# A change to a kernel

A Trainium2 kernel in raw Bass. Each change is traced through the code before it is run; then its result is given, and at the end why.

## The inputs

From the reference program:

~~~python
D_MODEL = 1024
BATCH = 1
SEQ = 256
DEPTH = 1
MIX_WIDTH = D_MODEL
HEAD_DIM = 64
ATTN_WIDTH = MIX_WIDTH // 2
N_ATTN_HEADS = ATTN_WIDTH // HEAD_DIM
CONV_WIDTH = MIX_WIDTH - ATTN_WIDTH
CONV_GROUPS = 8
CONV_KERNEL = 31
MOBA_BLOCK = 256
MOBA_TOPK = 3
Q_CHUNK = 32
N_BUCKETS = 32
MAX_DISTANCE = 1024
FFN_HIDDEN = 2816
FFN_CONV = 3
EPS = 1e-6
NEG = -1e30
kernel_name = "hymba_moba_conformer_convffn_adaln"
_drawn_inputs = setup_inputs
def setup_inputs(seed: int = 0) -> dict:
    key = jax.random.key(seed)
    ks = jax.random.split(key, 20)
    D, F = D_MODEL, FFN_HIDDEN
    n_in = 3 * ATTN_WIDTH + 2 * CONV_WIDTH
    nrm = jax.random.normal
    f32 = jnp.float32
    return {
        "x": nrm(ks[0], (BATCH, SEQ, D), f32),
        "c": nrm(ks[1], (BATCH, D), f32),
        "rel_bias": 0.5 * nrm(ks[2], (N_ATTN_HEADS, N_BUCKETS), f32),
        "ada_w": 0.5 * D ** -0.5 * nrm(ks[3], (DEPTH, D, 6 * D), f32),
        "ada_b": 0.02 * nrm(ks[4], (DEPTH, 6 * D), f32),
        "norm1_g": 1.0 + 0.05 * nrm(ks[5], (DEPTH, D), f32),
        "w_in": D ** -0.5 * nrm(ks[6], (DEPTH, D, n_in), f32),
        "q_norm_g": 1.0 + 0.05 * nrm(ks[7], (DEPTH, HEAD_DIM), f32),
        "k_norm_g": 1.0 + 0.05 * nrm(ks[8], (DEPTH, HEAD_DIM), f32),
        "conv_dw_w": CONV_KERNEL ** -0.5 * nrm(ks[9], (DEPTH, CONV_KERNEL, CONV_WIDTH), f32),
        "conv_dw_b": 0.02 * nrm(ks[10], (DEPTH, CONV_WIDTH), f32),
        "conv_norm_g": 1.0 + 0.05 * nrm(ks[11], (DEPTH, CONV_WIDTH), f32),
        "conv_norm_b": 0.02 * nrm(ks[12], (DEPTH, CONV_WIDTH), f32),
        "w_out": MIX_WIDTH ** -0.5 * nrm(ks[13], (DEPTH, MIX_WIDTH, D), f32),
        "norm2_g": 1.0 + 0.05 * nrm(ks[14], (DEPTH, D), f32),
        "w_up": D ** -0.5 * nrm(ks[15], (DEPTH, D, 2 * F), f32),
        "ffn_dw_w": FFN_CONV ** -0.5 * nrm(ks[16], (DEPTH, FFN_CONV, 2 * F), f32),
        "ffn_dw_b": 0.02 * nrm(ks[17], (DEPTH, 2 * F), f32),
        "w_down": F ** -0.5 * nrm(ks[18], (DEPTH, F, D), f32),
    }
def setup_inputs(seed=0):
    import zlib
    import numpy as np
    out = dict(_drawn_inputs(seed))
    spreads = {}
    factors = {'rel_bias': 2.933,
     'ada_b': 2.775,
     'norm1_g': 6.585,
     'q_norm_g': 8.0,
     'k_norm_g': 8.0,
     'conv_dw_b': 8.0,
     'conv_norm_g': 7.189,
     'conv_norm_b': 29.733,
     'norm2_g': 3.757,
     'ffn_dw_b': 8.0}
    for name, (base, spread) in spreads.items():
        noise = np.random.default_rng([zlib.crc32(name.encode()), seed]).standard_normal(out[name].shape)
        drawn = base * np.exp(spread * noise) if base else spread * noise
        out[name] = __import__('jax').numpy.asarray(drawn.astype(out[name].dtype))
    for name, factor in factors.items():
        out[name] = (out[name] * factor).astype(out[name].dtype)
    return out
~~~

## The kernel

This version passes the check below. Parts that the changes do not touch are left out, as marked.

~~~python
import math
from contextlib import ExitStack
import numpy as np
import concourse.bass as bass
from concourse import mybir
D_MODEL, SEQ = 1024, 256
HEADS, HEAD_DIM = 8, 64
CONV_TAPS, FFN_TAPS = 31, 3
FFN_HIDDEN = 2816
N_BUCKETS, MAX_DISTANCE = 32, 1024
EPS, NEG = 1e-6, -1e30
P = 128
KT = D_MODEL // P
ST = SEQ // P
CT = D_MODEL // 2 // P
FT = FFN_HIDDEN // P
SLOT = 2048
ADA_GROUPS = [(0, 1, 2, 3), (4, 5, 10, 11), (6, 7, 8, 9)]
UP_DOWN = [("up", 0), ("up", 1)]
for _i in range(FT // 2):
# ... lines 21 to 28 stand in the diff
          ("ada", 3), ("ada", 4), ("ada", 5), ("ada", 6), ("ada", 7), ("conv", 2)]
_ada = KT
for _s in [("conv", j) for j in range(FIRST, CT)] + [("qk", j) for j in range(CT)] + [("v", 0), ("v", 1)]:
    if _s not in STREAM:
        STREAM.append(_s)
    for _ in range(ADA_AFTER.get(_s, 0)):
        STREAM.append(("ada", _ada))
# ... lines 36 to 42 stand in the diff
RAW, PARTS = 6, 3
PIECE = SLOT // 4
COLS = {}
_at = 0
for _name, _n in [("c", KT), ("norm1_g", KT), ("norm2_g", KT), ("sh1_b", KT), ("sc1_b", KT), ("sh2_b", KT),
                  ("sc2_b", KT), ("conv_w", CT * CONV_TAPS), ("conv_b", CT), ("gn_g", CT), ("gn_b", CT),
                  ("ffn_w", 2 * FT * FFN_TAPS), ("ffn_b", 2 * FT), ("q_g", 1), ("k_g", 1)]:
    COLS[_name] = (_at, _n)
    _at += _n
# ... lines 52 to 58 stand in the diff
    nf = np.maximum(d, 1).astype(np.float32)
    large = exact + (np.log(nf / np.float32(exact)) / np.float32(math.log(MAX_DISTANCE / exact))
# ... lines 61 to 63 left out
def hymba_layer(nc, stream, x_t, x_rows, cols_in, ada_b_gates, rel_bias, out):
# ... lines 65 to 68 left out
    with ctx:
        def sb(name, shape, dt=f32):
            return ctx.enter_context(nc.sbuf_tensor(name, shape, dt))
        def sem(name):
            return ctx.enter_context(nc.semaphore(name))
        bank = [ctx.enter_context(nc.psum_tensor(f"bank{i}", [P, 512], f32)) for i in range(8)]
# ... lines 75 to 78 left out
        xmod = sb("xmod", [P, KT, SEQ])
        act_hi = sb("act_hi", [P, KT, SEQ], f32r)
        act_lo = sb("act_lo", [P, KT, SEQ], f32r)
        xr = sb("xr", [P, ST, D_MODEL])
        gate = sb("gate", [P, 2, D_MODEL])
        cols = sb("cols", [P, N_COLS])
        silu_c = sb("silu_c", [P, KT])
        gates_b = sb("gates_b", [P, 512])
        mod_rows = sb("mod_rows", [P, 512])
        scale = sb("scale", [P, 2, KT])
# ... lines 89 to 91 left out
        ident = sb("ident", [P, P])
        ones = sb("ones", [P, P])
        half_mean = sb("half_mean", [P, P])
        to_group = sb("to_group", [P, 8, 16])
        from_group = sb("from_group", [16, 8, P])
        pick = sb("pick", [P, 1])
        table = sb("table", [HEADS, N_BUCKETS])
        bias_rows = sb("bias_rows", [HEADS, 384])
        bias = sb("bias", [P, HEADS, SEQ])
        glu_gate = sb("glu_gate", [P, 2, SEQ])
        glu = sb("glu", [P, CT, SEQ + CONV_TAPS - 1])
        conv = sb("conv", [P, CT, SEQ])
        gn_stat = sb("gn_stat", [P, ST * 8])
# ... lines 105 to 111 stand in the diff
        q_gain = sb("q_gain", [P, 1])
        v = gate[:, 1, :].rearrange("p (t n) -> p t n", t=ST)
        prob = sb("prob", [P, 3, 384])
        prob_t = sb("prob_t", [P, 2, 384])
        peak = sb("peak", [P, 2 * HEADS])
        npeak = sb("npeak", [P, 2 * HEADS])
        total = sb("total", [P, 2 * HEADS])
        rtotal = sb("rtotal", [P, 2 * HEADS])
# ... lines 120 to 133 left out
        raw_ready = [sem(f"raw_ready{i}") for i in range(RAW)]
        cols_ready, xt_left, xt_right, xr_ready = (sem(s) for s in ("cols_ready", "xt_left", "xt_right", "xr_ready"))
        gates_b_ready, table_ready = sem("gates_b_ready"), sem("table_ready")
        rows_filled, rows_stored, bias_ready = sem("rows_filled"), sem("rows_stored"), sem("bias_ready")
        norm1_copied, norm1_turned, norm1_read, norm1_scale = (
            sem(s) for s in ("norm1_copied", "norm1_turned", "norm1_read", "norm1_scale"))
        pool_step, ones_ready, consts_ready = sem("pool_step"), sem("ones_ready"), sem("consts_ready")
        ada_used, w_used = sem("ada_used"), sem("w_used")
        hi_piece, lo_piece = sem("hi_piece"), sem("lo_piece")
# ... lines 143 to 149 stand in the diff
        sig_ready, glu_ready = sem("sig_ready"), sem("glu_ready")
        tap = sem("tap")
        qk_raw, qk_sq_ready, qk_ssq, qk_std, qk_inverted, qk_turned, qk_rs, qk_bc, qk_normed = (
            sem(s) for s in ("qk_raw", "qk_sq_ready", "qk_ssq", "qk_std", "qk_inverted", "qk_turned", "qk_rs", "qk_bc", "qk_normed"))
        v_ready, rinv_ready, xhat_ready, mixed = sem("v_ready"), sem("rinv_ready"), sem("xhat_ready"), sem("mixed")
        scores, biased, peaked, exped, inverted, normed, turned, turned_copied, attended, att_hi, att_lo = (
            sem(s) for s in ("scores", "biased", "peaked", "exped", "inverted", "normed", "turned", "turned_copied",
                             "attended", "att_hi", "att_lo"))
        gn_mean, gn_centred, gn_sq, gn_ssq, gn_std, gn_inverted, gn_turned, gn_rs, gn_bc, gn_scaled, gn_silu, mix_hi, mix_lo = (
            sem(s) for s in ("gn_mean", "gn_centred", "gn_sq", "gn_ssq", "gn_std", "gn_inverted", "gn_turned", "gn_rs", "gn_bc", "gn_scaled",
# ... lines 160 to 165 left out
        out_part, out_ready, out_left, stored = sem("out_part"), sem("out_ready"), sem("out_left"), sem("stored")
        def col(name, i=0):
            a, _ = COLS[name]
# ... lines 169 to 172 left out
        def slot(kind, i):
            return raw[:, AT[kind, i] % RAW, :]
        def arrived(eng, kind, i):
            n = AT[kind, i]
            eng.wait_ge(raw_ready[n % RAW], 16 * (n // RAW + 1))
# ... lines 178 to 190 stand in the diff
            sp.dma_start(xt[:, 0:KT // 2, :], x_t[:, 0:KT // 2, :]).then_inc(xt_left, 16)
            sp.dma_start(xt[:, KT // 2:, :], x_t[:, KT // 2:, :]).then_inc(xt_right, 16)
            sp.dma_start(cols[:, :], cols_in).then_inc(cols_ready, 16)
            for n, (kind, i) in enumerate(STREAM):
                if n >= RAW:
                    k0, i0 = STREAM[n - RAW]
                    if k0 == "ada":
                        sp.wait_ge(ada_used, i0 + 1)
                    else:
                        sp.wait_ge(lo_done, SP_AT[k0, i0] + 1)
                sp.dma_start(raw[:, n % RAW, :], stream[n]).then_inc(raw_ready[n % RAW], 16)
                if (kind, i) == ("v", 1):
# ... lines 203 to 209 stand in the diff
            for i in range(2 * ST - 1):
                sp.wait_ge(out_ready, i + 1)
# ... lines 212 to 216 left out
        def _(pool):
# ... lines 218 to 247 left out
            def fill_rows(some):
                for b, lo, hi in some:
                    n = hi - lo + 1
                    nc.gpsimd.tensor_copy(bias_rows[:, P - 1 + lo:P + hi],
                                          table[:, b:b + 1].to_broadcast([HEADS, n])).then_inc(rows_filled, 1)
            for k in range(POOL_LOWS):
# ... lines 254 to 257 left out
                nc.gpsimd.tensor_tensor(act_lo[:, k, :], xmod[:, k, :], act_hi[:, k, :].bitcast(f32),
                                        ALU.subtract).then_inc(xn_lo_pool, 1)
            fill_rows(buckets[27:])
# ... lines 261 to 267 stand in the diff
            for t in range(ST):
                pool.wait_ge(x2_part, 2 * t + 1)
                nc.gpsimd.tensor_tensor(xr[:, t, 0:512], xr[:, t, 0:512], tmp[:, 2 * t, :], ALU.add).then_inc(x2_left, 1)
            for k in range(1, KT, 2):
                pool.wait_ge(xn2_hi, k + 1)
                nc.gpsimd.tensor_tensor(act_lo[:, k, :], xt[:, k, :], act_hi[:, k, :].bitcast(f32),
                                        ALU.subtract).then_inc(xn2_lo_pool, 1)
            pool.wait_ge(out_part, 2 * ST)
# ... lines 276 to 278 left out
        def _(act):
            def split_hi(m):
                if m >= len(SPLIT):
                    return
                arrived(act, *SPLIT[m])
                if m >= PARTS:
                    act.wait_ge(w_used, m - PARTS + 1)
                nc.scalar.activation(w_hi[:, m % PARTS, :], slot(*SPLIT[m]), ACT.Copy).then_inc(hi_done, 1)
# ... lines 287 to 326 left out
            def qk_raw_out(j):
                act.wait_ge(w_used, SP_AT["qk", j] + 1)
                nc.scalar.activation(qk[:, j, :], bank[j % 2][:, :], ACT.Copy).then_inc(qk_raw, 1)
                if j >= 2:
                    act.wait_ge(qk_ssq, j - 1)
                nc.scalar.activation(qk_sq[:, j % 2, :], bank[j % 2][:, :], ACT.Square).then_inc(qk_sq_ready, 1)
            def after(m):
                kind, i = SPLIT[m]
                if kind == "conv":
                    conv_gate(i)
# ... lines 337 to 342 stand in the diff
            for m in range(SP_AT["v", 1] + 1):
                if m >= 1:
                    after(m - 1)
                if 1 <= m <= SP_AT["v", 1] - 2:
                    split_hi(m + 2)
            def exps(h):
                for t, (a, b, _) in enumerate(ROWS):
# ... lines 350 to 353 left out
            def turn_copy(h):
# ... lines 355 to 357 left out
                nc.scalar.activation(prob_t[:, h % 2, :], bank[2][:, 0:384], ACT.Copy).then_inc(turned_copied, 1)
            def att_hi_part(j):
                act.wait_ge(attended, 2 * j + 2)
# ... lines 361 to 368 stand in the diff
                    nc.scalar.activation(xmod[:, CT + j, :], conv[:, j, :], ACT.Silu, bias=col("gn_b", j)).then_inc(gn_silu, 1)
            nc.scalar.activation(half2[:, 0:1], eps[:, :], ACT.Exp)
            act.wait_ge(w_used, SP_AT["v", 1] + 1)
            for t in range(ST):
                nc.scalar.activation(v[:, t, :], bank[4 + t][:, :], ACT.Copy).then_inc(v_ready, 1)
            exps(0)
            for h in range(HEADS):
                if h % 2 == 0 and h >= 2:
                    att_hi_part(h // 2 - 1)
                if h + 1 < HEADS:
# ... lines 379 to 390 stand in the diff
                t = i // 2
                if i == 2 * ST - 1:
                    act.wait_ge(x2_half, t + 1)
                    act.wait_ge(x2_sq_last, 1)
                    nc.scalar.activation(rms2[:, t:t + 1], ssq2[:, i:i + 1], ACT.Sqrt, scale=1.0 / D_MODEL,
# ... lines 396 to 413 left out
            for k in range(KT):
                act.wait_ge(x2_turned, k - k % 2 + 2)
                nc.scalar.activation(xt[:, k, :], bank[k // 2][:, (k % 2) * SEQ:(k % 2) * SEQ + SEQ], ACT.Identity,
                                     scale=scale[:, 1, k:k + 1], bias=shift[:, 1, k:k + 1]).then_inc(xn2_full, 1)
            split_hi(SP_AT["up", 2])
            def tap_two(t):
# ... lines 420 to 422 left out
                for g in range(2):
                    nc.scalar.activation(ug[:, t % 2, g, :], bank[4 + 2 * (t % 2) + g][:, 0:SEQ], ACT.Identity,
                                         scale=col("ffn_w", (g * FT + t) * FFN_TAPS + 2),
# ... lines 426 to 447 left out
        def _(dve):
            def split_lo(m):
                if m >= len(SPLIT):
                    return
                dve.wait_ge(hi_done, m + 1)
                arrived(dve, *SPLIT[m])
                if m >= PARTS:
                    dve.wait_ge(w_used, m - PARTS + 1)
                nc.vector.tensor_tensor(w_lo[:, m % PARTS, :], slot(*SPLIT[m]),
                                        w_hi[:, m % PARTS, :].bitcast(f32), ALU.subtract).then_inc(lo_done, 1)
# ... lines 458 to 473 left out
            def xn_low(k):
                dve.wait_ge(xn_full, k + 1)
                dve.wait_ge(xn_hi, k + 1)
                nc.vector.tensor_tensor(act_lo[:, k, :], xmod[:, k, :], act_hi[:, k, :].bitcast(f32),
                                        ALU.subtract).then_inc(xn_lo, 1)
            def norm1_columns(k):
                dve.wait_ge(norm1_turned, k + 1)
                columns = bank[6 + k % 2]
                nc.vector.tensor_tensor(shift[:, 0, k:k + 1], columns[:, 2 * k:2 * k + 1], col("sh1_b", k), ALU.add)
                nc.vector.tensor_tensor(scale[:, 0, k:k + 1], columns[:, 2 * k + 1:2 * k + 2], col("sc1_b", k),
                                        ALU.add).then_inc(norm1_read, 1)
                dve.wait_ge(norm1_read, k + 1)
# ... lines 486 to 497 stand in the diff
                                        cols_of("sc2_b").rearrange("p (q j) -> p q j", q=2), ALU.add).then_inc(mod_cols_read, 1)
                dve.wait_ge(mod_cols_read, 1)
                nc.vector.scalar_tensor_tensor(scale[:, 1, :], scale[:, 1, :], 1.0, cols_of("norm2_g"), ALU.add,
                                               ALU.mult).then_inc(mod_cols_read, 1)
                dve.wait_ge(mod_cols_read, 2)
            for k in range(KT):
                nc.vector.tensor_tensor(xt[:, k, :], xt[:, k, :], rinv[:, :], ALU.mult).then_inc(xhat_ready, 1)
# ... lines 505 to 517 left out
            def taps(n):
                for n_tap in range(done_taps[0], min(done_taps[0] + n, len(TAPS))):
                    j, i = TAPS[n_tap]
                    if glus[0] <= j:
                        return
                    w = col("conv_w", j * CONV_TAPS + i)
                    if i == 0:
                        dve.wait_ge(glu_ready, j + 1)
                        nc.vector.tensor_scalar(conv_sum(j), glu[:, j, 0:SEQ], w, col("conv_b", j), ALU.mult,
# ... lines 527 to 534 stand in the diff
                kind, j = SPLIT[m]
                if kind == "conv":
                    dve.wait_ge(sig_ready, j + 1)
                    nc.vector.tensor_tensor(glu[:, j, CONV_TAPS - 1:], bank[4 + j if j < FIRST else j % 2][:, SEQ:2 * SEQ],
                                            glu_gate[:, j % 2, :], ALU.mult).then_inc(glu_ready, 1)
                    glus[0] += 1
            dve.wait_ge(consts_ready, 1)
            for m in range(SP_AT["v", 0] + 1):
                if m >= 1:
# ... lines 544 to 556 stand in the diff
                    dve.wait_ge(gn_bc, j // 2 + 1)
                    half = slice((j % 2) * SEQ, (j % 2) * SEQ + SEQ)
                    nc.vector.scalar_tensor_tensor(conv[:, j, :], conv[:, j, :], col("gn_g", j),
                                                   bank[GN_BANK[j // 2]][:, half], ALU.mult, ALU.mult).then_inc(gn_scaled, 1)
            def mix_parts():
                for j in range(CT):
                    dve.wait_ge(gn_silu, j + 1)
                    nc.vector.tensor_copy(act_hi[:, CT + j, :], xmod[:, CT + j, :]).then_inc(mix_hi, 1)
                for j in range(CT):
                    dve.wait_ge(mix_hi, j + 1)
                    nc.vector.tensor_tensor(act_lo[:, CT + j, :], xmod[:, CT + j, :], act_hi[:, CT + j, :].bitcast(f32),
                                            ALU.subtract).then_inc(mix_lo, 1)
            def qk_normalise(j):
                dve.wait_ge(qk_bc, j + 1)
# ... lines 571 to 591 stand in the diff
                    dve.wait_ge(turned, h - 2)
                for t, (a, b, c) in enumerate(ROWS):
                    n = 2 * h + t
                    nc.vector.tensor_tensor_reduce(prob[:, h % 3, a:b], bank[h % 2][:, a:b], bias[:, h, SEQ - 1 - c::-1],
                                                   1.0, 2 * NEG, ALU.add, ALU.max, peak[:, n:n + 1]).then_inc(biased, 1)
                dve.wait_ge(biased, 2 * h + 2)
                nc.vector.tensor_scalar(npeak[:, 2 * h:2 * h + 2], peak[:, 2 * h:2 * h + 2], -1.0, None,
                                        ALU.mult).then_inc(peaked, 1)
            def normalise(h):
# ... lines 601 to 603 left out
                for t, (a, b, _) in enumerate(ROWS):
                    n = 2 * h + t
                    last = nc.vector.tensor_scalar(prob[:, h % 3, a:b], prob[:, h % 3, a:b], rtotal[:, n:n + 1], None,
                                                   ALU.mult)
                last.then_inc(normed, 1)
            def att_lo_part(j):
                dve.wait_ge(att_hi, j + 1)
                nc.vector.tensor_tensor(act_lo[:, j, :], bank[3][:, 0:SEQ], act_hi[:, j, :].bitcast(f32),
                                        ALU.subtract).then_inc(att_lo, 1)
            dve.wait_ge(bias_ready, 16)
            add_bias(0)
# ... lines 615 to 645 stand in the diff
                nc.vector.reciprocal(rinv2[:, t:t + 1], rms2[:, t:t + 1]).then_inc(x2_rs, 1)
                dve.wait_ge(x2_rs, t + 1)
                nc.vector.tensor_scalar(diag[:, t, :], ident[:, :], rinv2[:, t:t + 1], None, ALU.mult).then_inc(x2_diag, 1)
            def gated_mixer(i):
                half = slice((i % 2) * 512, (i % 2) * 512 + 512)
                dve.wait_ge(mixed, i + 1)
                nc.vector.tensor_tensor(tmp[:, i, :], bank[OUT_BANK + i][:, :], gate[:, 0, half], ALU.mult).then_inc(x2_part, 1)
            for t in range(ST):
# ... lines 654 to 658 left out
                nc.vector.tensor_tensor(xr[:, t, 512:], xr[:, t, 512:], tmp[:, 2 * t + 1, :], ALU.add).then_inc(x2_right, 1)
            dve.wait_ge(x2_right, ST)
# ... lines 661 to 667 stand in the diff
                if k % 2 == 1:
                    dve.wait_ge(xn2_hi, k)
                    nc.vector.tensor_tensor(act_lo[:, k - 1, :], xt[:, k - 1, :], act_hi[:, k - 1, :].bitcast(f32),
                                            ALU.subtract).then_inc(xn2_lo, 1)
# ... lines 672 to 721 left out
        def _(pe):
# ... lines 723 to 734 left out
                pe.wait_ge(hi_done, m + 1)
# ... lines 736 to 750 stand in the diff
                last.then_inc(mod_cols_ready, 1)
            def keep_clock(n, to):
                for _ in range(n):
                    nc.tensor.transpose(bank[to][:, 0:P], ident[:, :], ident[:, :])
            pe.wait_ge(ones_ready, 1)
            for _ in range(8):
                nc.tensor.matmul(bank[3][:, 0:P], ones[:, :], ones[:, :], start=True, stop=True)
# ... lines 758 to 825 left out
            def pair(m, to):
                for c in range(2):
                    for k in range(KT):
                        last = product(bank[to][:, c * SEQ:(c + 1) * SEQ], weights(m, k * 2 * P + c * P, P),
# ... lines 830 to 839 stand in the diff
                pe.wait_ge(glu_ready, j - 1)
                pair(m, j % 2)
                later_ada(("conv", j))
            def qk_squares(j):
                pe.wait_ge(qk_sq_ready, j + 1)
                for t in range(ST):
                    for part in range(2):
# ... lines 847 to 857 left out
            for j in range(CT):
                m = SP_AT["qk", j]
                ready(m)
                if j < 2:
                    pe.wait_ge(glu_ready, CT - 1 + j)
                else:
                    pe.wait_ge(qk_sq_ready, j - 1)
                pair(m, j % 2)
                if j >= 1:
                    qk_squares(j - 1)
# ... lines 868 to 903 stand in the diff
                    if c % 2 == 1:
                        last.then_inc(gn_bc, 1)
            def v_half(i, t):
                m = SP_AT["v", i]
                ready(m)
                for k in range(KT // 2):
                    kk = i * KT // 2 + k
# ... lines 911 to 939 stand in the diff
                    last = nc.tensor.matmul(bank[h % 2][:, a:b], qk[r, j, t * P:(t + 1) * P], qk[r, j, SEQ:SEQ + b - a],
                                            start=True, stop=True)
                last.then_inc(scores, 1)
            def head_turn(h):
# ... lines 944 to 949 stand in the diff
                last.then_inc(turned, 1)
            def head_values(h):
                pe.wait_ge(turned_copied, h + 1)
                r = slice(64 * (h % 2), 64 * (h % 2) + 64)
                if h % 2 == 0 and h >= 2:
                    pe.wait_ge(att_lo, h // 2)
                nc.tensor.matmul(bank[3][r, 0:SEQ], v[:, 0, h * 64:(h + 1) * 64], prob_t[:, h % 2, 0:SEQ],
# ... lines 957 to 966 stand in the diff
                if k >= CT:
                    pe.wait_ge(mix_lo, k - CT + 1)
                else:
                    pe.wait_ge(att_lo, k + 1)
                for b in banks:
                    t, n = b // 2, b % 2
                    last = product(bank[OUT_BANK + b][:, :], acts(k, t * P, P),
                                   weights(m, (i % 2) * D_MODEL + n * 512, 512), i == 0, i == KT - 1)
# ... lines 975 to 1020 stand in the diff
                    out_part(7, [b]).then_inc(mixed, 1)
# ... lines 1022 to 1028 stand in the diff
                pe.wait_ge(x2_diag, t + 1)
                pe.wait_ge(x2_left, t + 1)
                pe.wait_ge(x2_right, t + 1)
                for k in range(KT):
                    last = nc.tensor.matmul(bank[k // 2][:, (k % 2) * SEQ + t * P:(k % 2) * SEQ + (t + 1) * P],
                                            xr[:, t, k * P:(k + 1) * P], diag[:, t, :], start=True, stop=True)
# ... lines 1035 to 1057 left out
            def up(t):
# ... lines 1059 to 1086 left out
def _layout(x, c, rel_bias, ada_w, ada_b, norm1_g, w_in, q_norm_g, k_norm_g, conv_dw_w, conv_dw_b, conv_norm_g,
# ... lines 1088 to 1095 left out
    ada = a["ada_w"][0].reshape(KT, P, 12, 512)
# ... lines 1097 to 1153 left out
~~~

## The check

Each version is built for the chip and then run in the instruction-level simulator with its race detector on. The run must end, and the outputs must be finite and agree with the reference within bounds. A version can fail by a data race, a semaphore race, a deadlock, NaN or inf, wrong values, a read of memory that it has not written, or a refusal by the build. The simulator fills memory that was never written with NaN and refuses most reads of bytes that still belong to an earlier tile. The race detector takes semaphore waits and drains, with what follows from them, as order. Queue order serves between TensorE's matmuls and transposes, except in the row-tile case below; on another engine it does not order a compute instruction's write after an earlier compute instruction's read, whatever the distance. It also counts as data races, when nothing orders them, two engines on one PSUM bank and 32-partition quadrant, reads included; two matmuls from different row tiles of one tiling mode into one bank and quadrant; and two Pool instructions in which different Q7 cores both read or both write the same 16 partitions, the cores being counted from each operand's start partition. A wait on an engine's compute instruction covers its earlier compute instructions. Most reads of SBUF or PSUM bytes last written under another tensor's name are refused, padding included.

## Change 1, to the kernel above

~~~diff
--- before.py
+++ after.py
@@ -21,8 +21,11 @@
     if _i + 1 < FT // 2:
         UP_DOWN += [("up", 2 * _i + 2), ("up", 2 * _i + 3)]
     UP_DOWN += [("down", _i)]
-ADA_AFTER = {("conv", 2): 1, ("conv", 3): 1, ("qk", 0): 1, ("qk", 1): 1, ("qk", 2): 1, ("qk", 3): 2}
-ADA_AT_HEAD = (2, 2, 1)
+ADA_AFTER = {("conv", 2): 2, ("conv", 3): 2, ("qk", 0): 2, ("qk", 1): 2, ("qk", 2): 2, ("qk", 3): 2}
+ADA_IN_V = (1, 1)
+ADA_AT_HEAD = (1, 1)
+TAPS_A_TILE = 13
+TAPS_AT_HEAD = (2, 8, 6)
 SHARED_K = 3
 FIRST = 2
 STREAM = [("ada", 0), ("conv", 0), ("ada", 1), ("ada", 2), ("conv", 1),
@@ -36,7 +39,7 @@
         _ada += 1
 ADA_LATE = range(_ada, 3 * KT)
 STREAM += [("ada", n) for n in ADA_LATE] + [("out", j) for j in range(4)] + UP_DOWN
-OUT_TILES = [0, 1, 4, 5, 6, 7, 2, 3]
+OUT_TILES = list(range(KT))
 SPLIT = [x for x in STREAM if x[0] != "ada"]
 AT = {x: n for n, x in enumerate(STREAM)}
 SP_AT = {x: m for m, x in enumerate(SPLIT)}
@@ -52,7 +55,6 @@
 N_COLS = _at
 TAPS = [(t, i) for p in (0, 2) for i in range(CONV_TAPS) for t in (p, p + 1)]
 PAIR_TAPS = (len(TAPS) // 2, len(TAPS))
-CONV_BANK = (7, 3)
 def bucket_ranges():
     d = np.arange(SEQ)
     exact = N_BUCKETS // 2
@@ -105,7 +107,7 @@
         gn_inv = sb("gn_inv", [P, ST * 8])
         gn_rstd = sb("gn_rstd", [8, SEQ])
         qk = sb("qk", [P, CT, 2 * SEQ])
-        qk_sq = gate[:, 0, :].rearrange("p (a b) -> p a b", a=2)
+        qk_sq = xr[:, 0, :].rearrange("p (a b) -> p a b", a=2)
         qk_stat = sb("qk_stat", [P, ST * 16])
         qk_inv = sb("qk_inv", [P, ST * 16])
         qk_rstd = sb("qk_rstd", [16, SEQ])
@@ -143,7 +145,7 @@
         hi_done, lo_done = sem("hi_done"), sem("lo_done")
         silu_c_ready, xsq_left, xsq_right, ssq_ready, rms_ready = (
             sem(s) for s in ("silu_c_ready", "xsq_left", "xsq_right", "ssq_ready", "rms_ready"))
-        mod_done, mod_rows_ready, mod_cols_ready = sem("mod_done"), sem("mod_rows_ready"), sem("mod_cols_ready")
+        mod_rows_ready, mod_cols_ready = sem("mod_rows_ready"), sem("mod_cols_ready")
         mod_cols_read = sem("mod_cols_read")
         gate_bc, gate_ready, gate2_ready = sem("gate_bc"), sem("gate_ready"), sem("gate2_ready")
         xn_full, xn_hi, xn_lo, xn_lo_pool = (sem(s) for s in ("xn_full", "xn_hi", "xn_lo", "xn_lo_pool"))
@@ -178,13 +180,15 @@
         def parts(m):
             return w_hi[:, m % PARTS, :], w_lo[:, m % PARTS, :]
         def conv_sum(j):
-            return bank[CONV_BANK[j // 2]][:, (j % 2) * SEQ:(j % 2) * SEQ + SEQ]
+            return conv[:, j, :]
         POOL_LOWS = 5
         ROWS = [(0, P, P), (P, 384, 0)]
-        GN_BANK = (6, 5)
+        QK_BANK = (0, 1, 3, 2)
         OUT_BANK = 4
-        HIGH_AT_HEAD = {0: SP_AT["out", 0], 2: SP_AT["out", 1], 4: SP_AT["out", 2], 5: SP_AT["out", 3], 6: SP_AT["up", 0]}
-        LOW_AT_HEAD = {1: SP_AT["out", 0], 4: SP_AT["out", 1], 5: SP_AT["out", 2], 6: SP_AT["out", 3], 7: SP_AT["up", 0]}
+        GN_BANK = (1, 0)
+        gn_area = bank[3][:, SEQ:2 * SEQ]
+        HIGH_AT_HEAD = {0: SP_AT["out", 0], 2: SP_AT["out", 1], 4: SP_AT["out", 2], 5: SP_AT["out", 3]}
+        LOW_AT_HEAD = {0: SP_AT["out", 0], 3: SP_AT["out", 1], 5: SP_AT["out", 2], 6: SP_AT["out", 3]}
         block = ctx.enter_context(nc.Block())
         @block.sync
         def _(sp):
@@ -203,7 +207,7 @@
                     sp.wait_ge(rows_stored, 16)
                     sp.dma_start(bias[:, :, :], bass.AP(toeplitz_rows.tensor, 0, [[1, P], [384, HEADS], [1, SEQ]])
                                  ).then_inc(bias_ready, 16)
-                if (kind, i) == ("qk", 3):
+                if (kind, i) == ("conv", 3):
                     sp.dma_start(gates_b[:, :], ada_b_gates).then_inc(gates_b_ready, 16)
                 if (kind, i) == ("up", 0):
                     sp.dma_start(xr[:, :, :], x_rows).then_inc(xr_ready, 16)
@@ -261,7 +265,7 @@
             pool.wait_ge(rows_filled, 2 + len(buckets))
             pool.dma_start(toeplitz_rows, bias_rows[:, :]).then_inc(rows_stored, 16)
             for g in range(2):
-                pool.wait_ge(gn_centred, g + 1)
+                pool.wait_ge(gn_centred, 1 if g == 0 else 3)
                 nc.gpsimd.tensor_tensor(xmod[:, 2 * g:2 * g + 2, :], conv[:, 2 * g:2 * g + 2, :],
                                         conv[:, 2 * g:2 * g + 2, :], ALU.mult).then_inc(gn_sq, 1)
             pool.wait_ge(xr_ready, 16)
@@ -337,6 +341,9 @@
                 elif kind == "qk":
                     qk_raw_out(i)
                     if i == CT - 1:
+                        for n, b in enumerate((3, 5)):
+                            act.wait_ge(gate_bc, n + 1)
+                            nc.scalar.activation(gate[:, 0, n * 512:n * 512 + 512], bank[b][:, :], ACT.Copy).then_inc(gate_ready, 1)
                         act.wait_ge(qk_ssq, CT)
                         nc.scalar.activation(qk_stat[:, :], bank[6][:, 0:ST * 16], ACT.Sqrt, scale=1.0 / HEAD_DIM,
                                              bias=eps[:, :]).then_inc(qk_std, 1)
@@ -361,8 +368,14 @@
                 nc.scalar.activation(act_hi[:, j, :], bank[3][:, 0:SEQ], ACT.Copy).then_inc(att_hi, 1)
             def gn_deviation():
                 act.wait_ge(gn_ssq, 1)
-                nc.scalar.activation(gn_stat[:, :], bank[6][:, 0:ST * 8], ACT.Sqrt, scale=1.0 / 64,
+                nc.scalar.activation(gn_stat[:, :], bank[0][:, 0:ST * 8], ACT.Sqrt, scale=1.0 / 64,
                                      bias=eps[:, :]).then_inc(gn_std, 1)
+            def mod_rows_out():
+                act.wait_ge(ada_used, 3 * KT)
+                nc.scalar.activation(mod_rows[:, :], bank[7][:, :], ACT.Copy).then_inc(mod_rows_ready, 1)
+            def gn_rstd_out():
+                act.wait_ge(gn_turned, 1)
+                nc.scalar.activation(gn_rstd[:, :], bank[0][0:8, SEQ:2 * SEQ], ACT.Copy).then_inc(gn_rs, 1)
             def gn_swish():
                 for j in range(CT):
                     act.wait_ge(gn_scaled, j + 1)
@@ -379,12 +392,16 @@
                     exps(h + 1)
                 turn_copy(h)
                 if h == 1:
+                    mod_rows_out()
+                elif h == 6:
                     gn_deviation()
-                if h == 4:
-                    gn_swish()
+                elif h == 7:
+                    gn_rstd_out()
                 if h in HIGH_AT_HEAD:
                     split_hi(HIGH_AT_HEAD[h])
             att_hi_part(CT - 1)
+            gn_swish()
+            split_hi(SP_AT["up", 0])
             nc.scalar.activation(half2[:, 0:1], eps[:, :], ACT.Sqrt)
             split_hi(SP_AT["up", 1])
             for i in range(2 * ST):
@@ -486,12 +503,9 @@
                 nc.vector.scalar_tensor_tensor(scale[:, 0, k:k + 1], scale[:, 0, k:k + 1], 1.0, col("norm1_g", k), ALU.add,
                                                ALU.mult).then_inc(norm1_scale, 1)
                 dve.wait_ge(norm1_scale, k + 1)
-            def mod_rows_out():
-                dve.wait_ge(mod_done, 2)
-                nc.vector.tensor_copy(mod_rows[:, :], bank[7][:, :]).then_inc(mod_rows_ready, 1)
             def norm2_columns():
                 dve.wait_ge(mod_cols_ready, 1)
-                turned_rows = bank[4][:, :].rearrange("p (j q r) -> p q j r", j=4, q=4)
+                turned_rows = bank[7][:, :].rearrange("p (j q r) -> p q j r", j=4, q=4)
                 nc.vector.tensor_tensor(shift[:, 1, :].rearrange("p (q j) -> p q j", q=2), turned_rows[:, 0:2, :, 0],
                                         cols_of("sh2_b").rearrange("p (q j) -> p q j", q=2), ALU.add)
                 nc.vector.tensor_tensor(scale[:, 1, :].rearrange("p (q j) -> p q j", q=2), turned_rows[:, 2:4, :, 0],
@@ -527,8 +541,7 @@
                                                 ALU.add).then_inc(tap, 1)
                     else:
                         dve.wait_ge(tap, TAPS.index((j, i - 1)) + 1)
-                        to = conv_sum(j) if i < CONV_TAPS - 1 else conv[:, j, :]
-                        nc.vector.scalar_tensor_tensor(to, glu[:, j, i:i + SEQ], w, conv_sum(j),
+                        nc.vector.scalar_tensor_tensor(conv_sum(j), glu[:, j, i:i + SEQ], w, conv_sum(j),
                                                        ALU.mult, ALU.add).then_inc(tap, 1)
                     done_taps[0] = n_tap + 1
             def after(m):
@@ -544,13 +557,19 @@
                     after(m - 1)
                 if 1 <= m <= SP_AT["v", 1] - 2:
                     split_lo(m + 2)
-                if 2 <= m:
-                    taps(14)
-            def gn_centre(g):
-                dve.wait_ge(gn_mean, g + 1)
-                dve.wait_ge(tap, PAIR_TAPS[g])
-                both = conv[:, 2 * g:2 * g + 2, :].rearrange("p a b -> p (a b)")
-                nc.vector.tensor_tensor(both, both, bank[GN_BANK[g]][:, :], ALU.subtract).then_inc(gn_centred, 1)
+                if m == SP_AT["qk", 2]:
+                    dve.wait_ge(ada_used, 2 * KT)
+                    dve.wait_ge(gates_b_ready, 16)
+                    nc.vector.tensor_tensor(gates_b[:, :], bank[2][:, :], gates_b[:, :], ALU.add).then_inc(mod_rows_ready, 1)
+                if m >= 2:
+                    taps(TAPS_A_TILE)
+            def gn_centre_pair():
+                dve.wait_ge(gn_mean, 1)
+                both = conv[:, 0:2, :].rearrange("p a b -> p (a b)")
+                nc.vector.tensor_tensor(both, both, bank[6][:, :], ALU.subtract).then_inc(gn_centred, 1)
+            def gn_centre(j):
+                dve.wait_ge(gn_mean, j)
+                nc.vector.tensor_tensor(conv[:, j, :], conv[:, j, :], gn_area, ALU.subtract).then_inc(gn_centred, 1)
             def gn_scale():
                 dve.wait_ge(gn_sq, 2)
                 for j in range(CT):
@@ -571,21 +590,16 @@
                 dve.wait_ge(qk_raw, j + 1)
                 for part, gain in enumerate((q_gain[:, :], col("k_g"))):
                     cut = slice(part * SEQ, (part + 1) * SEQ)
-                    nc.vector.scalar_tensor_tensor(qk[:, j, cut], qk[:, j, cut], gain, bank[j % 2][:, cut], ALU.mult,
+                    nc.vector.scalar_tensor_tensor(qk[:, j, cut], qk[:, j, cut], gain, bank[QK_BANK[j]][:, cut], ALU.mult,
                                                    ALU.mult).then_inc(qk_normed, 1)
             dve.wait_ge(qk_std, 1)
             nc.vector.reciprocal(qk_inv[:, :], qk_stat[:, :]).then_inc(qk_inverted, 1)
-            taps(4)
+            taps(2)
             dve.wait_ge(qk_turned, 1)
             nc.vector.tensor_copy(qk_rstd[:, :], bank[6][0:16, SEQ:2 * SEQ]).then_inc(qk_rs, 1)
-            taps(len(TAPS))
-            qk_normalise(0)
-            qk_normalise(1)
-            dve.wait_ge(mod_done, 1)
-            dve.wait_ge(gates_b_ready, 16)
-            nc.vector.tensor_tensor(gates_b[:, :], bank[2][:, :], gates_b[:, :], ALU.add).then_inc(mod_rows_ready, 1)
-            qk_normalise(2)
-            qk_normalise(3)
+            taps(10)
+            for j in range(CT):
+                qk_normalise(j)
             def add_bias(h):
                 dve.wait_ge(scores, h + 1)
                 if h >= 3:
@@ -615,31 +629,32 @@
             add_bias(1)
             for h in range(HEADS):
                 normalise(h)
-                if h == 4:
-                    gn_scale()
+                if 1 <= h < HEADS - 1:
+                    add_bias(h + 1)
+                if h % 2 == 0 and h >= 2:
+                    att_lo_part(h // 2 - 1)
                 if h == 0:
-                    gn_centre(0)
-                    gn_centre(1)
-                elif h + 1 < HEADS:
-                    add_bias(h + 1)
-                if h in (1, 2):
-                    dve.wait_ge(gate_bc, h)
-                    nc.vector.tensor_copy(gate[:, 0, h * 512 - 512:h * 512], bank[4][:, :]).then_inc(gate_ready, 1)
-                if h == 2:
+                    gn_centre_pair()
+                elif h == 2:
+                    norm2_columns()
+                elif h == 4:
+                    gn_centre(2)
+                elif h == 5:
+                    gn_centre(3)
+                elif h == 6:
                     dve.wait_ge(gn_std, 1)
                     nc.vector.reciprocal(gn_inv[:, :], gn_stat[:, :]).then_inc(gn_inverted, 1)
-                    mod_rows_out()
-                elif h == 3:
-                    dve.wait_ge(gn_turned, 1)
-                    nc.vector.tensor_copy(gn_rstd[:, :], bank[6][0:8, SEQ:2 * SEQ]).then_inc(gn_rs, 1)
-                    norm2_columns()
-                elif h == 5:
-                    mix_parts()
-                if h % 2 == 0 and h >= 2:
-                    att_lo_part(h // 2 - 1)
                 if h in LOW_AT_HEAD:
                     split_lo(LOW_AT_HEAD[h])
+                if h < len(TAPS_AT_HEAD):
+                    taps(TAPS_AT_HEAD[h])
+                elif h == len(TAPS_AT_HEAD):
+                    taps(len(TAPS))
+            gn_scale()
             att_lo_part(CT - 1)
+            mix_parts()
+            split_lo(SP_AT["up", 0])
+            split_lo(SP_AT["up", 1])
             dve.wait_ge(xr_ready, 16)
             def x2_diagonal(t):
                 dve.wait_ge(x2_std, t + 1)
@@ -661,7 +676,6 @@
             nc.vector.tensor_tensor_reduce(out_rows[:, 2 * ST - 1, :], xr[:, ST - 1, 512:], xr[:, ST - 1, 512:], 1.0, 0.0,
                                            ALU.mult, ALU.add, ssq2[:, 2 * ST - 1:]).then_inc(x2_sq_last, 1)
             x2_diagonal(1)
-            split_lo(SP_AT["up", 1])
             for k in range(KT):
                 dve.wait_ge(xn2_full, k + 1)
                 nc.vector.tensor_copy(act_hi[:, k, :], xt[:, k, :]).then_inc(xn2_hi, 1)
@@ -736,15 +750,10 @@
             def ada(n, to):
                 arrived(pe, "ada", n)
                 k = n % KT
-                if n == 2 * KT:
-                    pe.wait_ge(tap, PAIR_TAPS[0])
                 for q in range(4):
                     last = nc.tensor.matmul(bank[to][32 * q:32 * q + 32, :], silu_c[:, k:k + 1].to_broadcast([P, 32]),
                                             slot("ada", n)[:, 512 * q:512 * q + 512], start=(k == 0), stop=(k == KT - 1))
                 last.then_inc(ada_used, 1)
-            def ada_end(groups):
-                pe.wait_ge(ada_used, groups * KT)
-                nc.tensor.transpose(bank[7 if groups == 2 else 5][:, SEQ:SEQ + P], ident[:, :], ident[:, :]).then_inc(mod_done, 1)
             def turn_mod_rows(to):
                 for j in range(4):
                     last = nc.tensor.transpose(bank[to][:, j * P:(j + 1) * P], mod_rows[:, j * P:(j + 1) * P], ident[:, :])
@@ -830,10 +839,12 @@
                                        acts(k, 0, SEQ), k == 0, k == KT - 1)
                 last.then_inc(w_used, 1)
             ada_at = [KT]
+            def late_ada(n):
+                for _ in range(n):
+                    ada(ada_at[0], 2 if ada_at[0] < 2 * KT else 7)
+                    ada_at[0] += 1
             def later_ada(after):
-                for _ in range(ADA_AFTER.get(after, 0)):
-                    ada(ada_at[0], 2)
-                    ada_at[0] += 1
+                late_ada(ADA_AFTER.get(after, 0))
             for j in range(FIRST, CT):
                 m = SP_AT["conv", j]
                 ready(m)
@@ -868,36 +879,44 @@
                 later_ada(("qk", j))
             def qk_spread(j):
                 pe.wait_ge(qk_rs, 1)
-                if j >= 2:
-                    pe.wait_ge(qk_normed, 2 * (j - 1))
+                if j < 2:
+                    pe.wait_ge(qk_sq_ready, CT)
+                elif j == 2:
+                    pe.wait_ge(gate_ready, 2)
                 else:
-                    pe.wait_ge(qk_sq_ready, CT)
+                    pe.wait_ge(mod_rows_ready, 1)
                 for part in range(2):
-                    last = nc.tensor.matmul(bank[j % 2][:, part * SEQ:(part + 1) * SEQ], from_group[:, 4 * part + j, :],
+                    last = nc.tensor.matmul(bank[QK_BANK[j]][:, part * SEQ:(part + 1) * SEQ], from_group[:, 4 * part + j, :],
                                             qk_rstd[:, :], start=True, stop=True)
                 last.then_inc(qk_bc, 1)
-            def gn_means(g):
-                pe.wait_ge(tap, PAIR_TAPS[g])
+            def gn_means_pair():
+                pe.wait_ge(tap, PAIR_TAPS[0])
                 for c in range(2):
-                    last = nc.tensor.matmul(bank[GN_BANK[g]][:, c * SEQ:(c + 1) * SEQ], half_mean[:, :],
-                                            conv[:, 2 * g + c, :], start=True, stop=True)
+                    last = nc.tensor.matmul(bank[6][:, c * SEQ:(c + 1) * SEQ], half_mean[:, :], conv[:, c, :],
+                                            start=True, stop=True)
                 last.then_inc(gn_mean, 1)
+            def gn_mean_of(j):
+                pe.wait_ge(tap, PAIR_TAPS[1])
+                pe.wait_ge(att_lo, 2)
+                nc.tensor.matmul(gn_area, half_mean[:, :], conv[:, j, :], start=True, stop=True).then_inc(gn_mean, 1)
             def gn_squares():
+                pe.wait_ge(biased, 2 * (HEADS - 1))
                 for c in range(CT):
                     pe.wait_ge(gn_sq, c // 2 + 1)
                     for t in range(ST):
                         a = t * 8 + 2 * c
-                        last = nc.tensor.matmul(bank[6][:, a:a + 2], xmod[:, c, t * P:(t + 1) * P],
+                        last = nc.tensor.matmul(bank[0][:, a:a + 2], xmod[:, c, t * P:(t + 1) * P],
                                                 to_group[:, 0, 0:2], start=True, stop=True)
                 last.then_inc(gn_ssq, 1)
             def gn_turn():
                 pe.wait_ge(gn_inverted, 1)
                 for t in range(ST):
-                    last = nc.tensor.transpose(bank[6][0:8, SEQ + t * P:SEQ + (t + 1) * P], gn_inv[:, t * 8:(t + 1) * 8],
+                    last = nc.tensor.transpose(bank[0][0:8, SEQ + t * P:SEQ + (t + 1) * P], gn_inv[:, t * 8:(t + 1) * 8],
                                                ident[:, :])
                 last.then_inc(gn_turned, 1)
             def gn_spread():
                 pe.wait_ge(gn_rs, 1)
+                pe.wait_ge(biased, 2 * HEADS)
                 for c in range(CT):
                     last = nc.tensor.matmul(bank[GN_BANK[c // 2]][:, (c % 2) * SEQ:(c % 2) * SEQ + SEQ],
                                             from_group[0:8, c, :], gn_rstd[:, :], start=True, stop=True)
@@ -911,29 +930,27 @@
                     last = product(bank[4 + t][:, :], acts(kk, t * P, P), weights(m, k * 512, 512),
                                    kk == 0, kk == KT - 1)
                 return last
-            def late_ada(n):
-                for _ in range(n):
-                    ada(ada_at[0], 2 if ada_at[0] < 2 * KT else 7)
-                    ada_at[0] += 1
-                    if ada_at[0] == 2 * KT:
-                        ada_end(2)
+            def spread_gate(n, to):
+                nc.tensor.matmul(bank[to][:, :], ones[32 * n:32 * n + 1, :],
+                                 gates_b[32 * n:32 * n + 1, :], start=True, stop=True,
+                                 tile_position=(32 * n, 0)).then_inc(gate_bc, 1)
+            pe.wait_ge(mod_rows_ready, 1)
+            spread_gate(0, 3)
+            spread_gate(1, 5)
             v_half(0, 0)
             qk_squares(CT - 1)
+            pe.wait_ge(gate_ready, 2)
             v_half(0, 1).then_inc(w_used, 1)
+            late_ada(ADA_IN_V[0])
             qk_turn()
-            if ada_at[0] == 2 * KT:
-                ada_end(2)
-            late_ada(3)
-            qk_spread(0)
-            qk_spread(1)
             v_half(1, 0)
-            late_ada(1)
-            qk_spread(2)
-            qk_spread(3)
+            late_ada(ADA_IN_V[1])
+            for j in range(CT):
+                qk_spread(j)
             v_half(1, 1).then_inc(w_used, 1)
             def head_scores(h):
                 j, r = h // 2, slice(64 * (h % 2), 64 * (h % 2) + 64)
-                pe.wait_ge(qk_normed, max(2 * (j + 1), 2 * CT if h < 2 else 0))
+                pe.wait_ge(qk_normed, 2 * (max(j, h % 2) + 1))
                 if h >= 2:
                     pe.wait_ge(biased, 2 * (h - 1))
                 for t, (a, b, _) in enumerate(ROWS):
@@ -944,6 +961,8 @@
                 pe.wait_ge(normed, h + 1)
                 if h >= 1:
                     pe.wait_ge(turned_copied, h)
+                else:
+                    pe.wait_ge(qk_normed, 2 * CT)
                 for t in range(3):
                     last = nc.tensor.transpose(bank[2][:, t * P:(t + 1) * P], prob[:, h % 3, t * P:(t + 1) * P],
                                                ident[:, :])
@@ -957,10 +976,6 @@
                                  start=True, stop=False)
                 nc.tensor.matmul(bank[3][r, P:SEQ], v[:, 1, h * 64:(h + 1) * 64], prob_t[:, h % 2, SEQ:384],
                                  start=False, stop=True).then_inc(attended, 1)
-            def spread_gate(n):
-                nc.tensor.matmul(bank[4 if n < 2 else 2 + n][:, :], ones[32 * n:32 * n + 1, :],
-                                 gates_b[32 * n:32 * n + 1, :], start=True, stop=True,
-                                 tile_position=(32 * n, 0)).then_inc(gate_bc, 1)
             def out_part(i, banks=range(2 * ST)):
                 m, k = SP_AT["out", i // 2], OUT_TILES[i]
                 ready(m)
@@ -975,46 +990,42 @@
                 return last
             head_scores(0)
             head_scores(1)
-            gn_means(0)
-            pe.wait_ge(v_ready, ST)
-            gn_means(1)
+            gn_means_pair()
+            late_ada(ADA_AT_HEAD[0])
             for h in range(HEADS):
                 if 1 < h + 1 < HEADS:
                     head_scores(h + 1)
+                if h == 6:
+                    gn_squares()
                 head_turn(h)
                 if h == 0:
-                    spread_gate(0)
-                elif h == 1:
-                    gn_squares()
+                    late_ada(ADA_AT_HEAD[1])
+                    pe.wait_ge(v_ready, ST)
                 elif h == 2:
-                    pe.wait_ge(gate_ready, 1)
-                    spread_gate(1)
+                    pe.wait_ge(mod_rows_ready, 2)
+                    turn_mod_rows(7)
+                    pe.wait_ge(gn_centred, 1)
+                    out_part(0, [0, 1, 2])
                 elif h == 3:
-                    pe.wait_ge(mod_rows_ready, 2)
-                    pe.wait_ge(gate_ready, 2)
-                    turn_mod_rows(4)
-                    keep_clock(7, 5)
+                    pe.wait_ge(mod_cols_read, 2)
+                    out_part(0, [3])
+                elif h == 4:
+                    out_part(1, [0])
+                    gn_mean_of(2)
+                    out_part(1, [1, 2, 3]).then_inc(w_used, 1)
+                    pe.wait_ge(gn_centred, 2)
+                elif h == 5:
+                    gn_mean_of(3)
+                    pe.wait_ge(gn_centred, 3)
+                elif h == 6:
+                    out_part(2)
+                    gn_turn()
+                elif h == 7:
                     gn_spread()
-                elif h == 4:
-                    pe.wait_ge(mod_cols_read, 2)
-                    out_part(0, [0, 3])
-                    pe.wait_ge(gn_scaled, CT)
-                    out_part(0, [1, 2])
-                elif h == 5:
-                    out_part(1).then_inc(w_used, 1)
-                    out_part(2)
-                elif h == 6:
-                    out_part(3).then_inc(w_used, 1)
-                    out_part(4)
-                else:
-                    out_part(5).then_inc(w_used, 1)
-                if h < len(ADA_AT_HEAD):
-                    late_ada(ADA_AT_HEAD[h])
-                    if h == len(ADA_AT_HEAD) - 1:
-                        ada_end(3)
                 head_values(h)
-                if h == 2:
-                    gn_turn()
+            out_part(3).then_inc(w_used, 1)
+            out_part(4)
+            out_part(5).then_inc(w_used, 1)
             for t in range(ST):
                 out_part(6, [2 * t, 2 * t + 1])
                 for b in (2 * t, 2 * t + 1):
@@ -1022,7 +1033,7 @@
             nc.tensor.transpose(bank[3][:, 0:P], ident[:, :], ident[:, :]).then_inc(w_used, 1)
             for n in range(2):
                 pe.wait_ge(x2_part, n + 1)
-                spread_gate(2 + n)
+                spread_gate(2 + n, 4 + n)
             pe.wait_ge(biased, 2 * HEADS)
             pe.wait_ge(att_lo, CT)
             for t in range(ST):
~~~

### Trace

1. Hunks in order.
- Schedule constants: ada tiles per stage, TAPS_*, OUT_TILES in natural order.
- CONV_BANK goes: conv sums leave banks 7 and 3 for SBUF `conv`.
- `qk_sq` becomes a view of `xr`.
- `mod_done` is removed.
- New QK_BANK (0,1,3,2), GN_BANK (1,0), `gn_area` (upper half of bank 3), HIGH/LOW tables.
- The `gates_b` DMA moves earlier. Pool waits `gn_centred` 1 and 3.
- ACT takes the gate copies (banks 3, 5), `mod_rows_out` (bank 7) and `gn_rstd_out` (bank 0).
- DVE: in-loop gates add, split group-norm centring, new head loop.
- PE: ada without its tap wait, new spreads, group-norm steps and out-part placement.

2. Stream. ADA_AFTER sums to 12, so `_ada` ends at 20 and ADA_LATE is 20..23. PE issues 1+1 in v and 1+1 at heads, which makes four. Positions: qk1 19, ada15 21, qk2 22, ada16 23, v0 28, v1 29, ada20..23 30..33, out0..3 34..37, up0 38. Slot waits: v0 needs lo_done 7 and follows n=27, which needs ada_used 16. ada22 needs 19, out2 needs 21, up0 needs 23, up1 needs 24. Each `ada_used` producer is earlier on PE than the consumer, and DVE makes `lo_done` 7 before v0's low part, so no cycle shows in the slots.

3. DVE at m=6: `dve.wait_ge(ada_used, 2 * KT)`. ada 14 and 15 follow qk1 on PE. qk1 needs lo_done 6 (made at m=3) and glu_ready 4 (m=4), and qk_squares(0) needs ACT's first square. None needs DVE past m=6. v0's low part was queued at this m just before. The wait ends, and `gates_b_ready` follows n=13's DMA.

4. Can `mod_rows_ready` be met by the wrong increment? DVE raises it to 1 and ACT to 2. ACT first waits `ada_used, 3 * KT`; ada20 is issued after PE's `pe.wait_ge(mod_rows_ready, 1)`. ACT's increment therefore follows DVE's causally, and both waits have one meaning.

5. Gate spreads. Bank 3 and bank 5 take row tiles 0 and 32, in different banks. ACT waits gate_bc 1, 2 in after(qk3), after it has issued the square that qk_squares(3) needs. hi parts 8 and 9 were issued at m=6 and 7, so v_half(0,0) runs. `pe.wait_ge(gate_ready, 2)` stands before v_half(0,1) rewrites bank 5, and qk_spread(2) into bank 3 comes later still. gate_bc does not depend on ACT's later work: no circle.

6. `qk_spread` banks: 0 and 1 after qk_sq_ready 4, which covers ACT's reads; 3 after gate_ready; 2 after DVE's gates add. Then heads: scores(0) waits 2 normed, scores(1) waits 4, so bank 1 has been read. head_turn(0) waits qk_normed 8 before bank 2, and head_values(0) follows it, so bank 3 is free as well.

7. Bank 7: the removed `pe.wait_ge(tap, PAIR_TAPS[0])` guarded conv sums, now in SBUF. Is norm1's DVE read of bank 7 still before ada16? PE waited glu_ready 4, issued after those columns on DVE; a wait on an engine's compute instruction covers its earlier compute instructions. Afterwards: ACT reads after ada_used 24, PE transposes after mod_rows_ready 2, DVE reads after mod_cols_ready, and out_part(0,[3]) waits mod_cols_read 2. Each handoff has a wait.

8. Conv taps in place. Each tap waits the preceding tap of its j, so the read-modify-write is ordered; the first writes all of conv[j]. Counts: m=2..8 give 91, +2 +10 = 103, heads 2+8+6 = 119, the remaining 5 at h=3 make 124. Pair 0 needs 62, reached early. Whether an omitted alias uses `conv` earlier is not printed.

9. Centring. Bank 6: gn_means_pair follows qk_normed, hence the qk statistics reads. DVE centres at h=0, and `pe.wait_ge(gn_centred, 1)` precedes out_part into bank 6. At h=4, gn_mean_of(2) waits tap 124 and att_lo 2, so heads 2, 3 have left bank 3. DVE's att_lo_part(1) precedes gn_centre(2) in its h=4, so PE is released. PE waits gn_centred 2 before head_values(4).
At h=5 gn_mean_of(3) clears bits over head 4's finished half. The Trainium skill's PSUM page says `first_mm` clears bits and not data, so head 4's values stay. ACT reads bank 3 only at attended 6, after gn_centred 3.

10. Bank 0 at h=6: gn_squares waits biased 14, which ends head 6's read. gn_sq 2 comes from gn_centred 3 (DVE h=5). All 16 columns are written. ACT takes the deviation after turn_copy(6), DVE inverts, and PE's gn_turn follows out_part(2), whose att_lo 3 DVE makes before waiting gn_std. gn_rs precedes gn_spread; biased 16 frees bank 1. DVE reaches gn_scale after its loop, with gn_bc already issued ahead of head_values(7).

11. Weight slots: out3 needs w_used 11, from out_part(1,[1,2,3]) at h=4, and ACT asks at h=5. up0 needs 12 from out_part(3), which needs att_lo 4. DVE runs gn_scale, att_lo_part(3), mix_parts; ACT runs att_hi_part(3), gn_swish, split_hi(up0). That order lets mix_lo come before any up wait. up1 needs 13 from out_part(5), fed by mix_lo 2, which DVE issues before its up splits. OUT_TILES natural pairs k=i with weight half i%2, and the att_lo waits are monotone.

12. LOW at h=0: out0 needs hi from ACT h=0, which needs turned 1, from DVE's normalise(0) already issued. LOW 3, 5, 6 lag HIGH 2, 4, 5 by one head. v_ready is awaited at h=0 before v is read and before bank 4 or 5 is rewritten.

13. `qk_sq` in `xr`: same tensor name. The xr DMA follows up0, which waited ada_used 23, issued after qk_squares(3). Earlier omitted users of xr cannot be judged. Late spreads use banks 4 and 5 as before. gn_scale's reads of banks 0 and 1 precede mix_lo, which PE awaits before the x2 transposes.

14. Every printed handoff closes. The riskiest new access is gn_area sharing bank 3 with attention output; `pe.wait_ge(att_lo, 2)` with the two gn_centred waits closes it. Remaining doubt lies in omitted aliases of `conv` and `xr`. The forecast is a pass.

Verdict before the run: it passes the check (chance of passing: 86 in 100).

### Result

The version passed the check. It also gave the right result on a Trainium2 chip.

## Why change 1 passed

A near version deadlocked:

~~~text
DeadlockException: Deadlock detected!
simulate(): machine quiescent with 10 timeline(s) still parked — deadlock:
  Core 0: PE is stuck at I-2738 (EventSemaphore, just before kernel.py:957): qk_normed (Sem154) is 8 and must be >= 10. Everything found on this core that adds to it has run; DVE I-1218 (TensorScalarPtr, kernel.py:593) is the last in program order.
  Core 0: ACT is stuck at I-465 (Activation, kernel.py:359): peaked (Sem161) is 4 and must be >= 5. DVE I-1312 (TensorScalarPtr, kernel.py:612) would add 1, but comes 5 instructions after I-1308, where DVE is stuck; 3 more instructions would add to it.
[cut]
~~~

From that version to this one:

~~~diff
--- before.py
+++ after.py
@@ -951,5 +951,5 @@
             def head_scores(h):
                 j, r = h // 2, slice(64 * (h % 2), 64 * (h % 2) + 64)
-                pe.wait_ge(qk_normed, max(2 * (j + 1), 2 * (h + 1)))
+                pe.wait_ge(qk_normed, 2 * (max(j, h % 2) + 1))
                 if h >= 2:
                     pe.wait_ge(biased, 2 * (h - 1))
~~~

`qk_normalise(j)` raises `qk_normed` by 2 for each of four tiles, so it ends at 8 and no wait on it may ask for more. The changed wait in `head_scores` has two duties: tile `j` of `qk` must be normalised, and bank `h % 2` must no longer be needed by `qk_normalise(h % 2)`, since QK_BANK puts tiles 0 and 1 in banks 0 and 1.

`2 * (max(j, h % 2) + 1)` gives 2, 4, 4, 4, 6, 6, 8, 8 for heads 0 to 7. Head 1 gets 4, which covers the read of bank 1, and no head asks above 8.

The near version used `max(2 * (j + 1), 2 * (h + 1))`, treating every head as if it met a new bank. It gives 2, 4, 6, 8, then 10 at head 4. The message states exactly that: `qk_normed` "is 8 and must be >= 10", and everything that adds to it has run. Without `scores` 5, DVE likely stops in `add_bias(4)` at I-1308, so `peaked` stays 4 and ACT, which needs 5, parks too. The deciding rule, that a wait must not exceed all its increments, comes from the code and the message.

The trace in hindsight. The forecast was right. Step 6 decided it: "scores(0) waits 2 normed, scores(1) waits 4, so bank 1 has been read" is correct. It stops at two heads, though, and does not set the later values 4, 4, 6, 6, 8, 8 against the total of 8, which is where the near version fails. Steps 8 and 13 left open omitted aliases of `conv` and earlier users of `xr`, and step 7's order of the norm1 columns before `glu_ready` 4 rests partly on left-out lines. The simulator pass shows no fault there in this build; the separate chip run gave the right result.

To carry over. When a change rewrites a semaphore threshold as a formula of the loop index, evaluate it for every trip: compare the largest value with the total of the increments, and check that each value still covers the data and the PSUM bank it guards.
